# A change to a kernel

A Trainium2 kernel in Tile. Each change is traced through the code before it is run; then its result is given, and at the end why.

## The inputs

From the reference program:

~~~python
D_MODEL = 1024
BATCH = 1
SEQ = 256
DEPTH = 2
N_MIXERS = 2
N_HGRN_LAYERS = (DEPTH + 1) // 2
N_DSA_LAYERS = DEPTH // 2
HGRN_EXPAND = 128
HGRN_HEADS = D_MODEL // HGRN_EXPAND
HGRN_DK = HGRN_EXPAND
HGRN_DV = D_MODEL // HGRN_HEADS
HGRN_CHUNK = 32
ATT_HEADS = 16
ATT_HEAD_DIM = D_MODEL // ATT_HEADS
ATT_KV_HEADS = 2
ATT_GROUP = ATT_HEADS // ATT_KV_HEADS
IDX_HEADS = 8
IDX_HEAD_DIM = 64
TOPK_MAX = 256
Q_BLOCK = 128
DSA_SPLITS = (ATT_HEADS * ATT_HEAD_DIM, ATT_KV_HEADS * ATT_HEAD_DIM, ATT_KV_HEADS * ATT_HEAD_DIM,
              IDX_HEADS * IDX_HEAD_DIM, IDX_HEAD_DIM, IDX_HEADS)
DSA_IN_WIDTH = sum(DSA_SPLITS)
REL_BUCKETS = 32
REL_MAX_DIST = 128
D_FF = 2816
CONV_WIDTH = 3
EPS = 1e-6
NEG_BIG = -1e30
TINY = 1e-30
N_EVEN = (DEPTH + 1) // 2
N_ODD = DEPTH // 2
N_NORMS = 6
D_FF_2 = ((8 * D_MODEL // 3 + 127) // 128) * 128
FFN_RES = 0.5
SB_HEADS = 8
SB_HEAD_DIM = 64
SB_WIDTH = SB_HEADS * SB_HEAD_DIM
SB_BLOCK = 128
CONV_CH = D_MODEL // 2
def setup_inputs(seed=0):
    out = dict(first_inputs(seed))
    for name, value in second_inputs(seed + 1).items():
        if name != "x":
            out[name + "_2"] = value
    return out
def setup_inputs(seed=0):
    import zlib
    import numpy as np
    out = dict(_drawn_inputs(seed))
    spreads = {}
    factors = {'gla_b_gate_2': 8.0}
    for name, (base, spread) in spreads.items():
        noise = np.random.default_rng([zlib.crc32(name.encode()), seed]).standard_normal(out[name].shape)
        drawn = base * np.exp(spread * noise) if base else spread * noise
        out[name] = __import__('jax').numpy.asarray(drawn.astype(out[name].dtype))
    for name, factor in factors.items():
        out[name] = (out[name] * factor).astype(out[name].dtype)
    return out
~~~

## The kernel

This version passes the check below. Parts that the changes do not touch are left out, as marked.

~~~python
from contextlib import ExitStack
import numpy as np
import concourse.bass as bass
import concourse.tile as tile
from concourse import mybir
from concourse._compat import with_exitstack
F32 = mybir.dt.float32
F32R = mybir.dt.float32r
I32 = mybir.dt.int32
AF = mybir.ActivationFunctionType
OP = mybir.AluOpType
AX = mybir.AxisListType
PSUM = bass.MemoryType.PSUM
D = 1024
T = 256
# ... lines 16 to 26 left out
def _param_cols():
    off = 0
    for name, n in (
# ... lines 30 to 32 left out
        ("conv_dw_w_2", 124), ("conv_dw_b_2", 4), ("conv_ln_g_2", 4), ("conv_ln_b_2", 4),
# ... lines 34 to 39 left out
class Weights:
    def __init__(self, nc, ctx, tc, chunks, raw_bufs=3, bufs=4, ahead=3):
        self.nc = nc
        self.chunks = chunks
        self.raw_pool = ctx.enter_context(tc.tile_pool(name="wraw", bufs=raw_bufs))
        self.pool = ctx.enter_context(tc.tile_pool(name="wsplit", bufs=bufs))
        self.raw_bufs = raw_bufs
        self.ahead = ahead
        self.raw = {}
# ... lines 49 to 52 left out
        self.pool_cols = 0
# ... lines 54 to 58 left out
            t = self.raw_pool.tile([128, CW], F32, tag="raw", name=f"raw{c}")
# ... lines 60 to 62 left out
    def _queue(self):
# ... lines 64 to 67 left out
        while self.n_raw <= c:
            self._load()
        hi = self.pool.tile([128, CW], F32R, tag="whi", name=f"whi{c}")
        lo = self.pool.tile([128, CW], F32R, tag="wlo", name=f"wlo{c}")
        self.out[c] = (hi, lo)
        for i in range(2):
            self.pieces.append((c, i))
    def _low(self):
        if not self.open:
            return
        (c, i, pool_cols), self.open = self.open, None
        nc = self.nc
        hi, lo = self.out[c]
        raw = self.raw[c]
        n = self.chunks[c].shape[-1] // 2
        a = i * n
        if pool_cols and n > pool_cols:
            b = a + pool_cols
            nc.gpsimd.tensor_tensor(lo[:, a:b], raw[:, a:b], hi[:, a:b].bitcast(F32), OP.subtract)
            a = b
        b = (i + 1) * n
        nc.vector.tensor_tensor(lo[:, a:b], raw[:, a:b], hi[:, a:b].bitcast(F32), OP.subtract)
        if i == 1:
            self.raw.pop(c)
            self._load()
    def piece(self):
        if not self.pieces:
            return
        self._low()
        c, i = self.pieces.pop(0)
        n = self.chunks[c].shape[-1] // 2
        s = slice(i * n, (i + 1) * n)
        self.nc.scalar.activation(self.out[c][0][:, s], self.raw[c][:, s], AF.Copy)
        self.open = (c, i, self.pool_cols)
    def flush(self, low=False):
        while self.pieces:
            self.piece()
        if low:
            self._low()
    def catch_up(self):
        while self.pieces and self.pieces[0][0] <= self.pos + 1:
            self.piece()
        self._low()
    def start(self):
        for c in range(self.raw_bufs):
            t = self.raw[c] = self.raw_pool.tile([128, CW], F32, tag="raw", name=f"raw{c}")
            for s in (slice(0, CW // 2), slice(CW // 2, CW)) if c == 0 else (slice(0, CW),):
                self.nc.sync.dma_start(t[:, s], self.chunks[c][:, s])
                yield
        self.n_raw = self.raw_bufs
    def get(self):
        c = self.pos
        self.pos += 1
        while self.n_split <= c:
            self._queue()
        while self.pieces and self.pieces[0][0] <= c:
            self.piece()
        if self.open and self.open[0] <= c:
            self._low()
        self._queue()
        return self.out.pop(c)
@with_exitstack
def kernel_body(ctx: ExitStack, tc: tile.TileContext, a: dict, out: bass.AP, stop=None, dbg=None):
    nc = tc.nc
    ctx.enter_context(tc.manual_schedule())
    V, S, G, PE = nc.vector, nc.scalar, nc.gpsimd, nc.tensor
# ... lines 134 to 140 stand in the diff
        w = a[name]
        for i in idx:
            w = w[i]
        for c in range(w.shape[0]):
            chunks.append(w[c])
    add("hgrn_in"); add("hgrn_out")
    add("up", 0); add("down", 0)
    add("dsa_in"); add("dsa_v"); add("dsa_q"); add("dsa_out")
    add("up", 1); add("down", 1)
    for l in range(2):
        add("f1_in", l); add("f1_out", l)
        if l == 0:
            add("hyb_in"); add("hyb_out")
        else:
            add("gla_g"); add("gla_in"); add("gla_out")
        add("f2_in", l); add("f2_out", l)
    hT = st.tile([128, NK, T], F32, name="hT")
    xh = st.tile([128, NK, T], F32R, name="xh")
    xl = st.tile([128, NK, T], F32R, name="xl")
    par = cp.tile([128, NPAR], F32, name="par")
    W = Weights(nc, ctx, tc, chunks)
    start = W.start()
    nc.sync.dma_start(par[:, :8], a["par"][:, :8])
    next(start)
    for b in range(0, NK, 2):
        nc.sync.dma_start(hT[:, b:b + 2], a["x"][:, b:b + 2])
    next(start)
    next(start)
    nc.sync.dma_start(par[:, 8:], a["par"][:, 8:])
    ident = cp.tile([128, 128], F32, name="ident")
    nc.sync.dma_start(ident, a["ident"])
    for _ in start:
        pass
    W._queue()
    ones = cp.tile([128, 128], F32, name="ones")
    V.memset(ones, 1.0)
    def pcol(name, i=0, n=1):
        o = PARAMS[name][0] + i
        return par[:, o:o + n]
    g2 = cp.tile([128, 96], F32, name="g2")
    def post_gain(l, i):
        return g2[:, (l * 6 + i) * 8:(l * 6 + i + 1) * 8]
    class Stat:
        def __init__(self):
            self.n = 0
        def add(self, src, last=False, scale=1.0):
            if self.n == 0:
                self.acc = sm.tile([128, T], F32, tag="acc", name="acc", bufs=2)
                self.parts = [self.acc]
                S.activation(self.acc, src, AF.Square, scale=scale)
            else:
                sq = sm.tile([128, T], F32, tag="sq", name="sq", bufs=3)
                S.activation(sq, src, AF.Square, scale=scale)
                if last:
                    self.parts.append(sq)
                else:
                    G.tensor_tensor(self.acc, self.acc, sq, OP.add)
            self.n += 1
        def all(self, src, buf):
# ... lines 200 to 203 left out
            G.tensor_tensor(buf[:, 0:2], buf[:, 0:2], buf[:, 2:4], OP.add)
# ... lines 205 to 207 left out
        def sums(self):
            pss = [axp.tile([128, 512], F32, tag="ax", name="ps_st") for _ in range(2)]
# ... lines 210 to 228 left out
        if diag:
            dg = sm.tile([128, 2, 128], F32, tag="dg2", name="dg2", bufs=2)
            for i in range(w):
                c = slice(i, i + 1)
                V.tensor_scalar(t["u"][:, c], t["t"][:, c], t["r"][:, c], 1.5, OP.mult, OP.add)
            for i in range(w):
                c = slice(i, i + 1)
                V.tensor_scalar(dg[:, i], ident, t["u"][:, c], t["z"][:, c], OP.mult, OP.mult)
            V.tensor_tensor(t["y"], t["u"], t["z"], OP.mult)
            return t["y"], dg
        V.tensor_tensor(t["u"], t["t"], t["r"], OP.mult)
        V.scalar_tensor_tensor(t["y"], t["u"], 1.5, t["z"], OP.add, OP.mult)
        return t["y"]
    def spread(dg):
        ps = axp.tile([128, 512], F32, tag="ax", name="ps_sp")
        for tt in range(2):
            PE.matmul(ps[:, tt * 128:(tt + 1) * 128], ones, dg[:, tt], start=True, stop=True)
        return ps[:, :T]
    def spread_copy(ps):
        rb = sm.tile([128, T], F32, tag="rb", name="rb", bufs=2)
        S.activation(rb, ps, AF.Copy)
        return rb
    class Scale:
        def __init__(self, stat, begun=None, by_block=False):
            self.stat, self.begun, self.by_block = stat, begun, by_block
        def find(self):
            self.stat.finish()
            self.y = self.stat.y
        def found(self):
            self.rb = spread_copy(spread(self.stat.dg))
    class FinalScale:
        def __init__(self, stat, stat2, norm):
            self.stat, self.stat2, self.norm = stat, stat2, norm
            self.begun, self.by_block = None, False
        def find(self):
            self.stat.finish()
            r = self.stat.y
            t = sm.tile([128, 2], F32, tag="rr", name="rr", bufs=1)
            for i, ps in enumerate(self.stat2.sums()):
                V.tensor_scalar(t[:, i:i + 1], ps, r[:, i:i + 1], r[:, i:i + 1], OP.mult, OP.mult)
            y = rstd([t], 2, D)
            self.y = sm.tile([128, 2], F32, tag="ry", name="ry", bufs=1)
            V.tensor_tensor(self.y, y, r, OP.mult)
            self.dg = sm.tile([128, 2, 128], F32, tag="dg2", name="dg2", bufs=2)
            for i in range(2):
                V.tensor_scalar(self.dg[:, i], ident, self.y[:, i:i + 1], None, OP.mult)
        def found(self):
            self.rb = spread_copy(spread(self.dg))
            rp = spread(self.stat.dg)
            for i in range(NK):
                V.scalar_tensor_tensor(hT[:, i], hT[:, i], self.norm[:, i:i + 1], rp, OP.mult, OP.mult)
    def split_x(kb, gain):
        S.activation(xh[:, kb], hT[:, kb], AF.Copy, scale=gain[:, kb:kb + 1])
        V.scalar_tensor_tensor(xl[:, kb], hT[:, kb], gain[:, kb:kb + 1], xh[:, kb].bitcast(F32), OP.mult, OP.subtract)
# ... lines 283 to 290 stand in the diff
        def work(b, ps):
            g = evac(b, ps[:, 0]) if single else evac(b - 1, ps)
            if lag:
                next(g)
                for _ in range(2):
                    if b < nch * tiles // nk - 1:
                        W.piece()
                    step(behind)
                behind.append(g)
            else:
                for _ in g:
                    W.piece()
        c0 = 0
        if first or lead:
            slow = first and first.by_block
            c0 = min(nch, 2) if nk * 2 == tiles else 1
            nb = tiles * c0 // nk
            b0 = 0
            ws, pss = [], []
            if first and first.begun:
                w, t, joined = first.begun
                later.append([3, joined])
                ws, pss, b0 = [w], [t], 1
            while len(ws) < c0:
                ws.append(W.get())
            while 2 * len(pss) < nb:
                pss.append(mm_tile())
            early = first and not first.begun and not slow
            order = [(k, b, q) for q in ((0, 2), (1,)) for k in range(nk) for b in range(b0, nb)]
            if slow:
                order = [(k, b, (0, 2, 1)) for b in range(nb) for k in range(nk)]
            for k, b, q in order:
                if early and b == b0 and q == (1,) and k in (0, 6):
                    (first.found if k else first.find)()
                c, j = divmod(b * nk + k, tiles)
                for qq in q:
                    PE.matmul(pss[b // 2][:, b % 2], ws[c][qq == 2][:, j * 128:(j + 1) * 128], (ml if qq == 1 else mh)[:, k],
                              start=k == 0 and qq == 0 and (b % 2 == 0 or b == b0),
                              stop=k == nk - 1 and qq == 1 and (b % 2 == 1 or b == nb - 1))
            W.catch_up()
            if first:
                if not early:
                    later.extend(([1, first.find], [3, first.found]))
            for i, t in enumerate(pss):
                b = 2 * i + (not single)
                later.append([(1 if early else 3) + i, lambda b=b, t=t: work(b, t)])
        for c in range(c0, nch):
            hi, lo = W.get()
            if last:
                W.flush(low=True)
            for n, (j, q) in enumerate((j, q) for j in range(tiles) for q in (0, 1, 2)):
                b, k = divmod(c * tiles + j, nk)
                if k == 0 and q == 0 and (single or b % 2 == 0):
                    ps = mm_tile()
                PE.matmul(ps[:, 0 if single else b % 2], (lo if q == 2 else hi)[:, j * 128:(j + 1) * 128], (ml if q == 1 else mh)[:, k],
                          start=k == 0 and q == 0, stop=k == nk - 1 and q == 2)
                if n % 12 == 11:
                    tick()
                if k == nk - 1 and q == 2 and (single or b % 2 == 1):
                    work(b, ps)
                if n % 24 == 23:
# ... lines 352 to 359 stand in the diff
            hi, lo = W.get()
            kk, half = divmod(c, 2)
            if c == 2:
                drain(sides)
                evac, finish = after()
            if c == 2 or kk and gain is None:
                W.pool_cols = 512
                W.flush(low=True)
            for j in range(16):
                b, k = divmod(j, 4)
                b += half * 4
                o = pss[b // 2][:, b % 2]
                w = slice(j * 128, (j + 1) * 128)
                PE.matmul(o, hi[:, w], oh[kk][:, k], start=kk == 0 and k == 0 and b % 2 == 0, stop=False)
                PE.matmul(o, hi[:, w], ol[kk][:, k], start=False, stop=False)
                PE.matmul(o, lo[:, w], oh[kk][:, k], start=False, stop=kk == 1 and k == 3 and b % 2 == 1)
                if k == 3:
                    step(sides)
                    if not kk and gain is not None:
                        split_x(b, gain)
                    if kk and b % 2:
                        for _ in evac(b - 1, pss[b // 2]):
                            pass
            if c < 2:
                W.flush(low=c == 1)
        return finish()
    later = []
    def tick():
        for x in list(later):
            x[0] -= 1
            if x[0] <= 0:
                later.remove(x)
                x[1]()
    def run_a(nch, evac, sides=()):
        for c in range(nch):
            hi, lo = W.get()
            ps = mm_tile()
            for tt in range(2):
                o = ps[:, tt]
                for k in range(NK):
                    w = slice(k * 256, (k + 1) * 256)
                    x = slice(tt * 128, (tt + 1) * 128)
                    PE.matmul(o, xh[:, k, x], hi[:, w], start=k == 0, stop=False)
                    PE.matmul(o, xh[:, k, x], lo[:, w], start=False, stop=False)
                    PE.matmul(o, xl[:, k, x], hi[:, w], start=False, stop=k == NK - 1)
                    if k % 4 == 3:
                        tick()
                if tt == 1:
                    for _ in evac(c, ps):
                        W.piece()
                step(sides)
            W.flush()
    def step(sides):
        for s in list(sides):
            if next(s, "end") == "end":
                sides.remove(s)
    def drain(sides):
        while sides:
            step(sides)
    def staggered(gens):
        live = []
        gens = list(gens)
        while gens or live:
            if gens:
                live.append(gens.pop(0))
            for g in list(live):
                if next(g, "end") == "end":
                    live.remove(g)
            yield
    def alternate(gens):
        gens = list(gens)
        while gens:
            g = gens.pop(0)
            if next(g, "end") != "end":
                gens.append(g)
# ... lines 435 to 439 left out
    def after_plain(gain, pool):
        stat = Stat()
        def evac(b, ps):
# ... lines 443 to 446 left out
            for i, _ in bs:
                split_x(i, gain)
            for i, _ in bs:
# ... lines 450 to 452 left out
    def new_x(gain, buf, update, update_g, begun):
# ... lines 454 to 457 left out
        def lo(b):
            for i in (b, b + 1):
                V.scalar_tensor_tensor(xl[:, i], hT[:, i], gain[:, i:i + 1], xh[:, i].bitcast(F32), OP.mult, OP.subtract)
        def lo_g(b):
            hg = sm.tile([128, 2, T], F32, tag="hg2", name="hg", bufs=1)
            for i in (b, b + 1):
                S.activation(hg[:, i - b], hT[:, i], AF.Copy, scale=gain[:, i:i + 1])
            G.tensor_tensor(xl[:, b:b + 2], hg, xh[:, b:b + 2].bitcast(F32), OP.subtract)
        update_g(6)
        update(0)
        hi(0)
        update(2)
        hi(2)
        lo_g(2)
        update(4)
        hi(4)
        lo(0)
        hi(6)
        lo(4)
        lo(6)
        stat.all(hT, buf)
        return Scale(stat, begun)
    def after_norm(post, gain, pool, split=True):
        stat = Stat()
        fg = pool.tile([128, NK, T], F32, name="fg")
        if gain is not None:
            bh = pool.tile([128, NK, T], F32R, name="bh")
            bl = pool.tile([128, NK, T], F32R, name="bl")
            pg = sm.tile([128, NK], F32, tag="pg", name="pg", bufs=2)
            V.tensor_tensor(pg, post, gain, OP.mult)
        rest = []
        def parts(bs):
            if gain is not None:
                for i, p in bs:
                    V.scalar_tensor_tensor(bl[:, i], p, pg[:, i:i + 1], bh[:, i].bitcast(F32), OP.mult, OP.subtract)
            for i, p in bs:
                V.tensor_scalar(fg[:, i], p, post[:, i:i + 1], None, OP.mult)
        def evac(b, ps):
            if b == 0:
                warm_sqrt()
            bs = blocks(b, ps)
            for i, p in bs:
                stat.add(p, last=i == NK - 1)
            if gain is not None:
                for i, p in bs:
                    S.activation(bh[:, i], p, AF.Copy, scale=pg[:, i:i + 1])
            if bs[-1][0] < NK - 1:
                parts(bs)
            else:
                rest.append(lambda: parts(bs))
            yield
            if gain is not None and split:
                for i in ((0, 1), (2,), (3,), (4,), (5,), (6,), (7,), ())[b]:
                    split_x(i, gain)
# ... lines 512 to 517 stand in the diff
                    for k in range(NK):
                        c = slice(k * 128, (k + 1) * 128)
                        PE.matmul(o, w[0][:, c], mh[:, k], start=k == 0, stop=False)
                        PE.matmul(o, w[1][:, c], mh[:, k], start=False, stop=False)
                        PE.matmul(o, w[0][:, c], ml[:, k], start=False, stop=k == NK - 1)
                        if o is not psb and k == 2:
                            stat.finish()
                            rest[0]()
                        if o is psb and k == 0:
                            rp = spread(stat.dg)
            else:
                rest[0]()
                stat.finish()
                rp = spread(stat.dg)
            V.tensor_tensor(fg[:, 0], fg[:, 0], rp, OP.mult)
            rb = spread_copy(rp)
            def update(b, e=V, r=rp, n=2):
                for c in range(b, b + 2, n):
                    s = slice(c, c + n)
                    if c or b:
                        e.tensor_tensor(fg[:, s], fg[:, s], bc(r, n), OP.mult)
                    e.tensor_tensor(hT[:, s], hT[:, s], fg[:, s], OP.add)
                    if gain is None:
                        nc.sync.dma_start(out[:, s], hT[:, s])
            if gain is None:
                update(6, G, rb)
                update(0, n=1)
                update(2)
                update(4)
                return
            def joined():
                t = sm.tile([128, T], F32, tag="hg", name="hg", bufs=1)
                V.tensor_tensor(t, psb, rb, OP.mult)
                V.tensor_tensor(psa[:, 0], psa[:, 0], t, OP.add)
            return new_x(gain, fg, lambda b: update(b, n=1 if b == 0 else 2), lambda b: update(b, G, rb), (w, psa, joined))
        return evac, finish
    def after_final(norm, gain, pool):
        stat, stat2 = Stat(), Stat()
        ng = sm.tile([128, NK], F32, tag="pg", name="pg", bufs=2)
        V.tensor_tensor(ng, norm, gain, OP.mult)
        def evac(b, ps):
            if b == 0:
                warm_sqrt()
            V.tensor_tensor(hT[:, b], ps, hT[:, b], OP.add)
            split_x(b, ng)
            stat.add(hT[:, b], last=b == NK - 1)
            stat2.add(hT[:, b], last=b == NK - 1, scale=norm[:, b:b + 1])
            yield
        return evac, lambda: FinalScale(stat, stat2, norm)
    def ffn(r, after, conv=None):
        with tc.tile_pool(name="ffn", bufs=1, reuse_waits="tile") as fp, ExitStack() as up:
            ft = up.enter_context(tc.tile_pool(name="fft", bufs=2, reuse_waits="tile"))
            hh = fp.tile([128, NF, T], F32R, name="hh")
            hl = fp.tile([128, NF, T], F32R, name="hl")
            if conv is not None:
                us = [ft.tile([128, 2, T + 2], F32, name=f"u{i}", bufs=1) for i in range(3)]
                for u in us:
                    G.memset(u[:, :, 0:2], 0.0)
            def evac_conv(b, ps):
                j = b // 2
                u = us[j % 3]
                def w(i, k):
                    return pcol("ffn_conv_w", (conv * 3 + k) * 2 * NF + i * NF + j)
                V.tensor_tensor(u[:, :, 2:], ps, bc(r.rb, 2), OP.mult)
                for i in range(2):
                    S.activation(ps[:, i], u[:, i, 2:], AF.Identity, bias=pcol("ffn_conv_b", conv * 2 * NF + i * NF + j), scale=w(i, 2))
# ... lines 584 to 592 left out
                G.tensor_tensor(s, s, y[:, 1], OP.mult)
                split2(hh[:, j], hl[:, j], s, G)
            def evac_glu(b, ps):
# ... lines 596 to 601 left out
                G.tensor_tensor(s, s, u[:, 1], OP.mult)
                yield
                split2(hh[:, j], hl[:, j], s, G)
            W.pool_cols = 0
            run_b(22, NK, xh, xl, evac_glu if conv is None else evac_conv, first=r, lag=conv is not None)
            up.close()
            W.pool_cols = 0
# ... lines 609 to 611 left out
    def decay_levels(Ft, QE, KE, nh, lmask, AT, ready):
        while not ready():
# ... lines 614 to 625 left out
        for li, m in enumerate(LEVELS):
# ... lines 627 to 638 left out
            G.tensor_tensor(k4[:, :, 0], k4[:, :, 0], fo.to_broadcast([128, nh * nb, m]), OP.mult)
            V.tensor_tensor(q4[:, :, 1], q4[:, :, 1], fe.to_broadcast([128, nh * nb, m]), OP.mult)
            if m < 64:
                G.tensor_tensor(fo, fo, fe, OP.mult)
# ... lines 643 to 653 left out
    def decay_out(pool, heads, dv, I, gain, Gt, oh, ol, gated):
# ... lines 655 to 660 left out
        for i, (h, at) in enumerate(heads):
# ... lines 662 to 682 left out
        while not gated():
# ... lines 684 to 702 left out
    def hgrn(r, after):
        W.pool_cols = POOL['hgrn']
        with ExitStack() as ctx2:
            p = ctx2.enter_context(tc.tile_pool(name="hg", bufs=1, reuse_waits="tile"))
# ... lines 707 to 711 left out
            s = pcol("hgrn_lower_bounds", 0, 8)
# ... lines 713 to 718 left out
            I = p.tile([128, 2, D], F32, name="I")
# ... lines 720 to 722 left out
            lv = [ctx2.enter_context(ExitStack()) for _ in range(2)]
            for i in (1, 0):
                lp = lv[i].enter_context(tc.tile_pool(name=f"hgl{i}", bufs=1, reuse_waits="tile"))
# ... lines 726 to 738 left out
            def evac_q(b, ps):
                V.tensor_tensor(Q[b // 4][:, b % 4:b % 4 + 2], ps, bc(r.rb, 2), OP.mult)
                done.append(b)
                yield
            def evac_g(b, ps):
# ... lines 744 to 747 left out
                done.append(b + 10)
            done = []
            oh, ol = [None] * 2, [None] * 2
            def half(i):
                yield from decay_levels(Ft[i], Q[i], K[i], 4, lmask, AT[i], lambda: 4 * i + 2 in done)
                if i == 0:
                    lv[0].close()
                    pool.append(ctx2.enter_context(tc.tile_pool(name="hgo", bufs=1, reuse_waits="tile")))
                while not pool or 8 not in done:
# ... lines 757 to 761 left out
                for u in (0, 2):
                    hs = [(4 * i + h, AT[i][:, h]) for h in (u, u + 1)]
                    us.append(decay_out(po, hs, 128, I, pcol("hgrn_gate_norm"), Gt, oh[i][:, u:u + 2], ol[i][:, u:u + 2],
                                        lambda b=4 * i + u: b + 10 in done))
                yield from staggered(us)
                done.append(20 + i)
# ... lines 768 to 774 left out
            done.append(8)
            run_b(4, NK, xh, xl, evac_g, sides=sides)
            while 20 not in done:
                step(sides)
            return run_o(oh, ol, lambda: after(pool[0]), sides)
    def dsa(r, after):
        W.pool_cols = POOL['dsa']
        with tc.tile_pool(name="ds", bufs=1, reuse_waits="tile") as p, \
                tc.tile_pool(name="dsd", bufs=1, space=bass.MemoryType.DRAM) as dp:
# ... lines 784 to 794 left out
            cq = ch.enter_context(tc.tile_pool(name="dsc", bufs=1, reuse_waits="tile"))
# ... lines 796 to 819 left out
            def evac_q(b, ps):
                V.tensor_tensor(qT[:, b:b + 2], ps, bc(r.rb, 2), OP.mult)
                ready.append(b // 2)
                yield
            def choose():
                sc = p.tile([128, 384], F32, name="sc")
                for tt, h0, nh in ((0, 0, 8), (1, 0, 4), (1, 4, 4)):
                    n = (tt + 1) * 128
                    dst = sc[:, tt * 128:tt * 128 + n]
                    pss = [axp.tile([128, 512], F32, tag="ax", name="ps_ix") for _ in range(2)]
# ... lines 830 to 854 left out
                for u in range(8):
                    for lo, n in ((0, 128), (128, 256)):
                        d = bm[:, 2 * u:2 * u + 2, lo:lo + n]
                        G.tensor_tensor(d, d, bc(sc[:, lo:lo + n][:, ::-1], 2), OP.add)
                yield
            def heads(p):
                st = {}
                def logits(u):
                    pss = [axp.tile([128, 512], F32, tag="ax", name="ps_lg") for _ in range(2)]
# ... lines 864 to 901 left out
                def values(u):
# ... lines 903 to 911 left out
                    done.append(u)
                for n in range(11):
                    while n < 8 and n // 2 not in ready:
                        yield
                    for f, d in ((logits, 0), (turn, 2), (exps, 1), (turned, 2), (biased, 0), (values, 3)):
                        if 0 <= n - d < 8:
                            f(n - d)
                    yield
            def core():
                yield from choose()
                ch.close()
                with tc.tile_pool(name="dsh", bufs=1, reuse_waits="tile") as hp:
                    yield from heads(hp)
            ready = []
            done = []
            run_b(1, NK, xh, xl, evac_kw, first=r)
            run_b(2, NK, xh, xl, evac_scaled(qi, r))
            ps = axp.tile([128, 512], F32, tag="ax", name="ps_rb")
            PE.matmul(ps[0:32, :], rel, onehot, start=True, stop=True)
            bv = cq.tile([128, 512], F32, tag="rl", name="bv", bufs=2)[0:32]
            S.activation(bv, ps[0:32, :], AF.Copy)
            bd = dp.tile([32, 512], F32, name="bd")
            nc.scalar.dma_start(bd, bv)
            for lo, n in ((0, 128), (128, 256)):
                src = bass.AP(tensor=bd.tensor, offset=bd.offset, ap=[[1, 128], [512, 16], [1, n]])
                nc.scalar.dma_start(bm[:, :, lo:lo + n], src)
            sides = [core()]
            run_b(1, NK, xh, xl, evac_v, single=True, tiles=8, sides=sides)
            run_b(4, NK, xh, xl, evac_q, sides=sides)
            while 3 not in done:
                step(sides)
            return run_o(oh, ol, lambda: after(p), sides)
    def hyb(r, after, gain):
        W.pool_cols = POOL['hyb']
        with ExitStack() as ctx2:
            po = ctx2.enter_context(tc.tile_pool(name="hyo", bufs=1, reuse_waits="tile"))
            oh = [po.tile([128, 4, T], F32R, name=f"oh{i}") for i in range(2)]
            ol = [po.tile([128, 4, T], F32R, name=f"ol{i}") for i in range(2)]
            parts = ctx2.enter_context(ExitStack())
            p = parts.enter_context(tc.tile_pool(name="hy", bufs=1, reuse_waits="tile"))
            tri = p.tile([128, 128], F32, name="tri")
            nc.scalar.dma_start(tri, a["tri"])
            sbm = p.tile([128, 384], F32, name="sbm")
            nc.scalar.dma_start(sbm, a["sb_mask"])
            PAD = 30
            c = p.tile([128, 4, T + PAD], F32, name="c")
            G.memset(c[:, :, 0:PAD], 0.0)
            qT = p.tile([128, 4, T], F32, name="qT")
            kT = p.tile([128, 4, T], F32, name="kT")
            vt = p.tile([128, 2, 512], F32, name="vt")
            cv = p.tile([128, 4, T], F32, name="cv")
            cg = p.tile([128, 4, T], F32, name="cg")
            def evac_u(b, ps):
                t = p.tile([128, 2, T], F32, tag="ut", name="ut", bufs=2)
                V.tensor_tensor(t, ps, bc(r.rb, 2), OP.mult)
                yield
# ... lines 968 to 982 stand in the diff
                    if k == 0:
                        S.activation(cg[:, j], x, AF.Copy, scale=w)
                    else:
                        t = p.tile([128, T], F32, tag="tp", name="tp", bufs=4)
                        S.activation(t, x, AF.Copy, scale=w)
                        G.tensor_tensor(cg[:, j], cg[:, j], t, OP.add)
                for jj in (0, 2):
                    while jj + 1 not in conv_ready:
# ... lines 991 to 996 stand in the diff
                            tap_v(*dv.pop(0))
                        for _ in range(-(-len(gv) // n)):
# ... lines 999 to 1006 stand in the diff
                V.tensor_tensor(s, s, cv[:, 3], OP.add)
                while 3 not in done:
                    yield
                ps = axp.tile([128, 512], F32, tag="ax", name="ps_mu")
                PE.matmul(ps[:, :T], ones, s, start=True, stop=True)
                stat = Stat()
                for j in range(4):
                    V.scalar_tensor_tensor(cv[:, j], ps[:, :T], -1.0 / 512, cv[:, j], OP.mult, OP.add)
                    stat.add(cv[:, j], last=j == 3)
                yield
                stat.finish(512)
                yield
                rc = spread_copy(spread(stat.dg))
                V.tensor_tensor(cv, cv, bc(rc, 4), OP.mult)
                for j in range(4):
                    S.activation(cv[:, j], cv[:, j], AF.Silu, bias=pcol("conv_ln_b_2", j), scale=pcol("conv_ln_g_2", j))
                split2(oh[1], ol[1], cv)
                yield
            def heads():
                z, e, q, o = {}, {}, {}, {}
                def scores(h):
                    c = slice(h % 2 * 64, h % 2 * 64 + 64)
                    q[h] = ps = axp.tile([128, 512], F32, tag="ax", name="ps_z")
                    PE.matmul(ps[:, 0:256], kT[c, h // 2, 0:128], qT[c, h // 2], start=True, stop=True)
                    PE.matmul(ps[:, 256:384], kT[c, h // 2, 128:256], qT[c, h // 2, 128:256], start=True, stop=True)
                def masked(h):
                    z[h] = p.tile([128, 384], F32, tag="z", name="z", bufs=5)
                    e[h] = p.tile([128, 384], F32, tag="e", name="e", bufs=3)
                    V.scalar_tensor_tensor(z[h], q.pop(h)[:, :384], 0.125, sbm, OP.mult, OP.add)
                def log1p(h):
                    S.activation(e[h], z[h], AF.Abs)
                    S.activation(e[h], e[h], AF.Exp, scale=-1.0)
                    S.activation(e[h], e[h], AF.Ln, bias=1.0)
                def softplus(h):
                    V.scalar_tensor_tensor(e[h], z[h], 0.0, e[h], OP.max, OP.add)
                def suffix(h):
                    L = e.pop(h)
                    q[h] = ps = axp.tile([128, 512], F32, tag="ax", name="ps_sf")
                    PE.matmul(ps[:, 0:256], tri, L[:, 0:256], start=True, stop=False)
                    PE.matmul(ps[:, 128:256], ones, L[:, 256:384], start=False, stop=True)
                    PE.matmul(ps[:, 256:384], tri, L[:, 256:384], start=True, stop=True)
                def rest(h):
                    V.tensor_tensor(z[h], z[h], q.pop(h)[:, :384], OP.subtract)
                def exp(h):
                    S.activation(z[h], z[h], AF.Exp)
                def values(h):
                    if h % 2 == 0:
                        o[0] = axp.tile([128, 512], F32, tag="ax", name="ps_sv")
                    w = z.pop(h)
                    ps = o[0][h % 2 * 64:h % 2 * 64 + 64, 0:256]
                    d = slice(h * 64, (h + 1) * 64)
                    PE.matmul(ps, vt[:, 0, d], w[:, 0:256], start=True, stop=False)
                    PE.matmul(ps[:, 128:256], vt[:, 1, d], w[:, 256:384], start=False, stop=True)
                def split(h):
                    if h % 2:
                        split2(oh[0][:, h // 2], ol[0][:, h // 2], o[0][:, :T])
                        done.append(h // 2)
                for n in range(12):
                    while n < 8 and n // 2 not in ready:
                        yield
                    if n == 0:
                        S.preload_act_table_set("natural_log_exp_and_others")
                    for f, d in ((values, 4), (suffix, 2), (scores, 0), (log1p, 1), (exp, 3),
                                 (rest, 2), (masked, 0), (softplus, 1), (split, 4)):
                        if 0 <= n - d < 8:
                            f(n - d)
                    yield
            def evac_kq(b, ps):
                dst, c = (kT, qT)[b // 2 % 2], b // 4 * 2
                V.tensor_tensor(dst[:, c:c + 2], ps, bc(r.rb, 2), OP.mult)
                if dst is qT:
                    ready.extend((c, c + 1))
                yield
            ready, done, conv_ready = [], [], []
            sides = [dw()]
# ... lines 1082 to 1090 stand in the diff
                return after(ctx2.enter_context(tc.tile_pool(name="hyf", bufs=1, reuse_waits="tile")), split=False)
            return run_o(oh, ol, behind, sides, gain)
    def gla(r, after, gain):
        W.pool_cols = POOL['gla']
        with ExitStack() as ctx2:
            po = ctx2.enter_context(tc.tile_pool(name="glp", bufs=1, reuse_waits="tile"))
            oh = [po.tile([128, 4, T], F32R, name=f"oh{i}") for i in range(2)]
            ol = [po.tile([128, 4, T], F32R, name=f"ol{i}") for i in range(2)]
            parts = ctx2.enter_context(ExitStack())
            p = parts.enter_context(tc.tile_pool(name="gl", bufs=1, reuse_waits="tile"))
            lmask = p.tile([128, 7 * 128], I32, name="lmask")
            nc.scalar.dma_start(lmask, a["lmask"])
            I = p.tile([128, 2, D], F32, name="I")
            Gt = p.tile([128, 8, T], F32, name="Gt")
            AT = [p.tile([128, 2, 384], F32, name=f"AT{i}") for i in range(2)]
            Ft = [p.tile([128, 2, T], F32, name=f"Ft{i}") for i in range(2)]
            Q = [p.tile([128, 2, T], F32, name=f"Q{i}") for i in range(2)]
            K = [p.tile([128, 2, T], F32, name=f"K{i}") for i in range(2)]
            gp = parts.enter_context(ExitStack())
            lp = gp.enter_context(tc.tile_pool(name="gll", bufs=1, reuse_waits="tile"))
            wg = lp.tile([32, 512], F32, name="wg")
            nc.scalar.dma_start(wg, a["gla_wg"])
            glr = lp.tile([128, T], F32, name="glr")
            def evac_g(b, ps):
                V.tensor_tensor(glr, ps, r.rb, OP.mult)
                done.append(40)
                yield
            def gates():
                while 40 not in done:
                    yield
                pss = [axp.tile([128, 512], F32, tag="ax", name="ps_g") for _ in range(2)]
                for j in range(4):
                    PE.matmul(pss[j // 2][:, j % 2 * T:(j % 2 + 1) * T], wg[:, j * 128:(j + 1) * 128], glr[0:32], start=True, stop=True)
                S.preload_act_table_set("natural_log_exp_and_others")
                z = [lp.tile([128, 2 * T], F32, name=f"gz{i}") for i in range(2)]
                e = [lp.tile([128, 2 * T], F32, name=f"ge{i}") for i in range(2)]
                for j in range(4):
                    c = slice(j % 2 * T, (j % 2 + 1) * T)
                    S.activation(z[j // 2][:, c], pss[j // 2][:, c], AF.Identity, bias=pcol("gla_b_gate_2", j))
                yield
                for i in range(2):
                    V.scalar_tensor_tensor(e[i], z[i], -1.0, z[i], OP.mult, OP.min)
                for i in range(2):
                    S.activation(e[i], e[i], AF.Exp)
                    S.activation(e[i], e[i], AF.Ln, bias=1.0)
                yield
                for i in range(2):
                    V.scalar_tensor_tensor(z[i], z[i], 0.0, e[i], OP.min, OP.subtract)
                    S.activation(Ft[i].rearrange("p a b -> p (a b)"), z[i], AF.Exp, scale=1.0 / 16)
                yield
                done.append(41)
                gp.close()
                pool.append(parts.enter_context(tc.tile_pool(name="glo", bufs=1, reuse_waits="tile")))
            def evac_qk(b, ps):
# ... lines 1145 to 1147 left out
                else:
                    V.scalar_tensor_tensor(Q[i], ps, float(128 ** -0.5), bc(r.rb, 2), OP.mult, OP.mult)
                    done.append(i)
                yield
            def evac_r(b, ps):
# ... lines 1153 to 1156 left out
                done.append(b + 10)
            done = []
            pool = []
            def half(i):
                yield from decay_levels(Ft[i], Q[i], K[i], 2, lmask, AT[i], lambda: i in done and 41 in done)
                while 8 not in done:
                    yield
                us = []
                for u in range(2):
                    h = 2 * i + u
                    us.append(decay_out(pool[0], [(h, AT[i][:, u])], 256, I, pcol("gla_norm_g_2", 0, 2), Gt,
                                        oh[i][:, 2 * u:2 * u + 2], ol[i][:, 2 * u:2 * u + 2], lambda h=h: 2 * h + 10 in done))
                yield from staggered(us)
                done.append(20 + i)
# ... lines 1171 to 1174 left out
            done.append(8)
            run_b(4, NK, xh, xl, evac_r, sides=sides)
            while 20 not in done:
                step(sides)
            def behind():
                parts.close()
                return after(ctx2.enter_context(tc.tile_pool(name="glf", bufs=1, reuse_waits="tile")), split=False)
            return run_o(oh, ol, behind, sides, gain)
    gain = pcol("attn_norm", 0, 8)
    W.piece()
    W._low()
    for b in range(NK):
        split_x(b, gain)
    W.flush(low=True)
    W._queue()
    W.flush(low=True)
# ... lines 1191 to 1193 left out
    W._queue()
    W.flush(low=True)
    V.tensor_copy(g2, pcol("norm_g_2", 0, 96))
# ... lines 1197 to 1200 left out
    ng = [[pcol("norm_g_2", (l * 6 + i) * 8, 8) for i in range(6)] for l in range(2)]
# ... lines 1202 to 1207 left out
    phases = [
        lambda r: hgrn(r, plain(pcol("ffn_norm", 0, 8))),
        lambda r: ffn(r, plain(pcol("attn_norm", 8, 8)), conv=0),
        lambda r: dsa(r, plain(pcol("ffn_norm", 8, 8))),
        lambda r: ffn(r, final(pcol("final_norm", 0, 8), ng[0][0]), conv=1),
# ... lines 1213 to 1315 left out
~~~

## The check

Each version is built for the chip and then run in the instruction-level simulator with its race detector on. The run must end, and the outputs must be finite and agree with the reference within bounds. A version can fail by a data race, a semaphore race, a deadlock, NaN or inf, wrong values, a read of memory that it has not written, or a refusal by the build. The simulator fills memory that was never written with NaN and refuses most reads of bytes that still belong to an earlier tile. Tile gives a tile its slot at its first write; tiles of one tag take their slots in the order in which the code first writes them, while other ready work may be reordered; a deadlock over slots is found when the kernel is built. The race detector takes semaphore waits and drains, with what follows from them, as order. Queue order serves between TensorE's matmuls and transposes, except in the row-tile case below; on another engine it does not order a compute instruction's write after an earlier compute instruction's read, whatever the distance. It also counts as data races, when nothing orders them, two engines on one PSUM bank and 32-partition quadrant, reads included; two matmuls from different row tiles of one tiling mode into one bank and quadrant; and two Pool instructions in which different Q7 cores both read or both write the same 16 partitions, the cores being counted from each operand's start partition. A wait on an engine's compute instruction covers its earlier compute instructions. Most reads of SBUF or PSUM bytes last written under another tensor's name are refused, padding included.

## Change 1, to the kernel above

~~~diff
--- before.py
+++ after.py
@@ -134,7 +134,7 @@
     cp = ctx.enter_context(tc.tile_pool(name="const", bufs=1))
     st = ctx.enter_context(tc.tile_pool(name="state", bufs=1))
     sm = ctx.enter_context(tc.tile_pool(name="small", bufs=3))
-    mmp = ctx.enter_context(tc.tile_pool(name="mm", bufs=4, space=PSUM))
+    mmp = [ctx.enter_context(tc.tile_pool(name=f"mm{i}", bufs=2, space=PSUM)) for i in range(2)]
     axp = ctx.enter_context(tc.tile_pool(name="ax", bufs=4, space=PSUM))
     chunks = []
     def add(name, *idx):
@@ -283,8 +283,11 @@
     def split2(hi, lo, src, eng=None):
         S.activation(hi, src, AF.Copy)
         (eng or V).tensor_tensor(lo, src, hi.bitcast(F32), OP.subtract)
+    lent = [0, 1]
     def mm_tile():
-        return mmp.tile([128, 2, T], F32, tag="mm", name="mm")
+        i = lent.pop(0)
+        lent.append(i)
+        return mmp[i].tile([128, 2, T], F32, tag="mm", name="mm")
     def run_b(nch, nk, mh, ml, evac, sides=(), single=False, first=None, tiles=16, last=False, lead=False, lag=False):
         ps = None
         behind = []
@@ -352,8 +355,9 @@
                     step(sides)
             if not lag or c < nch - 1:
                 W.flush()
-        drain(behind)
-        W.flush()
+        if lag:
+            drain(behind)
+            W.flush()
     def run_o(oh, ol, after, sides=(), gain=None):
         pss = [mm_tile() for _ in range(4)]
         for c in range(4):
@@ -512,6 +516,7 @@
         def finish():
             if gain is not None:
                 w = W.get()
+                lent.sort()
                 psa = mm_tile()
                 psb = axp.tile([128, 512], F32, tag="ax", name="ps_b")[:, :T]
                 for o, mh, ml in ((psa[:, 0], xh, xl), (psb, bh, bl)):
@@ -968,15 +973,16 @@
                 S.activation(t[:, 1], t[:, 1], AF.Sigmoid)
                 G.tensor_tensor(c[:, b // 2, PAD:], t[:, 0], t[:, 1], OP.mult)
                 conv_ready.append(b // 2)
-            NP, SN = (13, 13, 13, 13), (11, 11, 11, 11)
+            NP, SN = (14, 14, 14, 14), (11, 11, 11, 11)
             def dw():
+                pv = []
                 def tap_v(j, k):
                     w = pcol("conv_dw_w_2", k * 4 + j)
                     x = c[:, j, k:k + T]
                     if k == NP[j]:
-                        V.tensor_scalar(cv[:, j], x, w, pcol("conv_dw_b_2", j), OP.mult, OP.add)
+                        V.tensor_scalar(pv[j % 2][:, j // 2], x, w, pcol("conv_dw_b_2", j), OP.mult, OP.add)
                     else:
-                        V.scalar_tensor_tensor(cv[:, j], x, w, cv[:, j], OP.mult, OP.add)
+                        V.scalar_tensor_tensor(pv[j % 2][:, j // 2], x, w, pv[j % 2][:, j // 2], OP.mult, OP.add)
                 def tap_g(j, k):
                     w = pcol("conv_dw_w_2", k * 4 + j)
                     x = c[:, j, k:k + T]
@@ -991,6 +997,9 @@
                         yield
                     dv = [(j, k) for k in range(NP[jj], 31) for j in (jj, jj + 1)]
                     gv = [(j, k) for k in range(NP[jj]) for j in (jj, jj + 1)]
+                    if not pv:
+                        lent.remove(1)
+                        pv.extend(mmp[1].tile([128, 2, T], F32, tag="mm", name="cv") for _ in range(2))
                     n = SN[jj]
                     while dv or gv:
                         for _ in range(-(-len(dv) // n)):
@@ -999,8 +1008,9 @@
                             tap_g(*gv.pop(0))
                         n -= 1
                         yield
-                for j in range(4):
-                    G.tensor_tensor(cv[:, j], cv[:, j], cg[:, j], OP.add)
+                    for j in (jj, jj + 1):
+                        V.tensor_tensor(cv[:, j], pv[j % 2][:, j // 2], cg[:, j], OP.add)
+                lent.append(1)
                 s = p.tile([128, T], F32, name="cs")
                 V.tensor_tensor(s, cv[:, 0], cv[:, 1], OP.add)
                 V.tensor_tensor(s, s, cv[:, 2], OP.add)
@@ -1082,9 +1092,9 @@
             run_b(4, NK, xh, xl, evac_u, first=r, sides=sides)
             run_a(2, evac_tok(vt, r), sides)
             sides.insert(0, heads())
-            W.pool_cols = 256
+            W.pool_cols = 384
             run_b(4, NK, xh, xl, evac_kq, sides=sides)
-            while 3 not in done:
+            while 3 not in done or 1 not in lent:
                 step(sides)
             def behind():
                 parts.close()
~~~

### Trace

1. The hunks, in order.
- `mmp` (one PSUM pool, 4 bufs) becomes two pools `mm0` and `mm1`, 2 bufs each, tag `mm`.
- `mm_tile` rotates `lent = [0, 1]` to choose the pool.
- At the end of `run_b`, `drain(behind)` and `W.flush()` run only when `lag`.
- `finish` of `after_norm` sorts `lent` before `psa`.
- `NP` goes from 13 to 14; `tap_v` accumulates in `pv[j % 2][:, j // 2]`.
- `dw` takes both `mm1` slots at its first use.
- `cv = pv + cg` moves to V, inside the `jj` loop, and `lent.append(1)` follows.
- `W.pool_cols` goes from 256 to 384; the wait loop adds `1 not in lent`.

2. Bank space. A `[128, 2, 256]` F32 tile is 2048 bytes per partition, one bank. 2 + 2 + 4 (`ax`) = 8 banks, which is all that the Trainium skill's PSUM page gives a partition. It fits as before.

3. Rotation. With both pools present, tiles go 0,1,0,1 and each pool has two slots. Tile n therefore waits for tile n-4, the distance of the old pool. `run_o` asks for four tiles, two from each pool, so `lent` must hold both; step 9 returns to this.

4. `lent.sort()`. At `finish`, the last tile n-1 still has unissued readers: `rest.append(lambda: parts(bs))` runs only at `k == 2` of `psa`'s matmuls. Could `psa` wait for that tile? If n-1 lies in pool 1, `psa` in pool 0 takes n-4's slot. If n-1 lies in pool 0, the older tile there is n-3. Either has all its `evac` instructions issued, since `parts` runs at once for every block before the last. PE does not wait on a later V instruction.

5. Removed `drain`/`flush`. Without `lag`, `behind` is never appended to. Where `c0 < nch`, the loop has already run `W.flush()`. Where `c0 == nch`, as in `run_b(1, NK, xh, xl, evac_kw, first=r)`, the tail flush is lost. `W.catch_up()` has split everything up to `pos + 1` and called `_low`. Anything left is split at the latest by the `get` that returns it, whose `while self.pieces and self.pieces[0][0] <= c` precedes its return. Raw tiles: chunks up to `pos + 1` have been lowered, so loads have run past the chunk queued next. No chunk is returned unsplit.

6. The loan of pool 1. Can V's first write to `pv` wait on a tile whose evacuation comes later on V? That would deadlock, so the first `run_b` of `hyb` is run by hand.
- After the sort `psa` is pool 0; `lent = [1, 0]`.
- `first.begun`: `pss = [psa]`; `c0 = 2`, `nb = 4`, so one more `mm_tile`, pool 1; `lent = [0, 1]`.
- `later` holds joined at 3, find at 1, found at 3, work(1) at 3, work(3) at 4.
- c = 2, n = 0: b = 4, `ps` from pool 0; `lent = [1, 0]`.
- n = 11: find. n = 23: `dw` starts and yields, since 1 is not in `conv_ready`.
- n = 35: joined, found, work(1), which runs `evac_u(0)`: `conv_ready` gets 0.
- n = 47: the fourth tick runs work(3), i.e. `evac_u(2)`: `conv_ready` gets 1. Then `work(5, ps)` runs. Only after that does `if n % 24 == 23` step `dw`.
- `dw` runs `lent.remove(1)`, leaving `[0]`, and requests two tiles of `mm1`.

At that moment the pool-1 tile `pss[1]` has its only read, `V.tensor_tensor(t, ps, bc(r.rb, 2), OP.mult)`, already issued. The other slot belongs to the preceding ffn, whose readers, `rest` included, are out. Both first writes wait only on earlier instructions.

7. Running on pool 0 alone. c = 3 takes the slot of `psa`, evacuated by work(1). `run_a` and `evac_kq` issue each tile's evacuation right after its last matmul, so tile n waits on tile n-2, already issued. V's tap instructions wait on `c` (G) and on V itself, not on later matmuls. `dw`'s `ps_mu` uses `ax`. This costs overlap but makes no cycle.

8. The taps. For jj = 0, `dv` has 34 entries (k 14..30, two channels) and `gv` 28. With n = 11, V pops 4, then 3 on each of the ten later trips, ending at 0 at n = 1. G pops 3,3,3,3,3,3,2,2,2,2,2 = 28. Neither reaches n = 0. `k == NP[j]` = 14 is the first V tap and writes without reading, so each half is written under the name `cv` before its first read; `cg` starts at k = 0. Taps 0..13 and 14..30 cover 31. j = 0,1 use half 0 of the two tiles and j = 2,3 half 1: four distinct regions.

Operand legality: `scalar_tensor_tensor` reads x from SBUF and one tensor from PSUM. The Trainium skill's PSUM page allows one PSUM tensor input to VectorE, and 4-byte writes. The closing add also has one PSUM input and sits on V; GpSimd, which cannot reach PSUM, no longer does it. S and G touch only `cg`, so V alone uses those two banks. The add's need of `cg` from G is a tracked dependency, and all of `gv` has been issued when the inner loop ends. `cv` in SBUF is first written by these adds, all four before `cv[:, 3]` is read.

9. Return of the loan. `lent.append(1)` follows the last `pv` read. `while 3 not in done or 1 not in lent` steps both generators: `dw` needs 22 trips and has nothing blocking it, since `conv_ready` 3 came at the end of the first `run_b`; `heads` has all `ready` entries after `evac_kq`. So the loop ends, `lent` is `[0, 1]`, and `run_o` gets pools 0,1,0,1. Its matmuls in pool 1 wait on V reads already issued. Stale sums? `start=kk == 0 and k == 0 and b % 2 == 0` clears the bank's bits before the odd block, and V writes do not set them, so the first pass overwrites.

10. `pool_cols = 384`: `_low` splits at `a + 384` when `n > pool_cols`, G writing the first part of `lo` and V the remainder, disjoint columns covering the half. `piece` records the value with the chunk, so no chunk mixes the two settings.

11. Weighing. The riskiest new access is V's first write of the borrowed `mm1` tiles, which could have closed a cycle with an unissued evacuation. It is closed by work(3) and `work(5, ps)` preceding `step(sides)` at n = 47, and by `lent.sort()` putting the b = 4 tile into pool 0. No surviving fault appears in the printed lines; the forecast is a pass, with residual doubt in the lines left out.

Verdict before the run: it passes the check (chance of passing: 84 in 100).

### Result

The version passed the check.

## Why change 1 passed

A near version deadlocked:

~~~text
DeadlockException: Deadlock detected!
Tile mm_11035 (needed by I-11163, InstMatmult from kernel.py::377) is waiting for a slot of tag 'mm' (without tag= or offset=, a tile's tag is its name) of pool 'mm0' (bufs=2); all of that tag's slots are held by mm_11033, mm_11034.
Tile whi146_11231 (needed by I-11242, InstActivation from kernel.py::100) is waiting for a slot of tag 'whi' of pool 'wsplit' (bufs=4); all of that tag's slots are held by whi142_10655, whi143_10764, whi144_11037, whi145_11161.
[cut]
~~~

From that version to this one:

~~~diff
--- before.py
+++ after.py
@@ -517,4 +517,5 @@
             if gain is not None:
                 w = W.get()
+                lent.sort()
                 psa = mm_tile()
                 psb = axp.tile([128, 512], F32, tag="ax", name="ps_b")[:, :T]
@@ -973,5 +974,5 @@
                 G.tensor_tensor(c[:, b // 2, PAD:], t[:, 0], t[:, 1], OP.mult)
                 conv_ready.append(b // 2)
-            NP, SN = (12, 12, 12, 12), (11, 11, 11, 11)
+            NP, SN = (14, 14, 14, 14), (11, 11, 11, 11)
             def dw():
                 pv = []
@@ -980,7 +981,7 @@
                     x = c[:, j, k:k + T]
                     if k == NP[j]:
-                        V.tensor_scalar(pv[j // 2][:, j % 2], x, w, pcol("conv_dw_b_2", j), OP.mult, OP.add)
+                        V.tensor_scalar(pv[j % 2][:, j // 2], x, w, pcol("conv_dw_b_2", j), OP.mult, OP.add)
                     else:
-                        V.scalar_tensor_tensor(pv[j // 2][:, j % 2], x, w, pv[j // 2][:, j % 2], OP.mult, OP.add)
+                        V.scalar_tensor_tensor(pv[j % 2][:, j // 2], x, w, pv[j % 2][:, j // 2], OP.mult, OP.add)
                 def tap_g(j, k):
                     w = pcol("conv_dw_w_2", k * 4 + j)
@@ -999,5 +1000,5 @@
                     if not pv:
                         lent.remove(1)
-                    pv.append(mmp[1].tile([128, 2, T], F32, tag="mm", name="cv"))
+                        pv.extend(mmp[1].tile([128, 2, T], F32, tag="mm", name="cv") for _ in range(2))
                     n = SN[jj]
                     while dv or gv:
@@ -1008,5 +1009,6 @@
                         n -= 1
                         yield
-                    V.tensor_tensor(cv[:, jj:jj + 2], pv[jj // 2], cg[:, jj:jj + 2], OP.add)
+                    for j in (jj, jj + 1):
+                        V.tensor_tensor(cv[:, j], pv[j % 2][:, j // 2], cg[:, j], OP.add)
                 lent.append(1)
                 s = p.tile([128, T], F32, name="cs")
@@ -1091,7 +1093,7 @@
             run_a(2, evac_tok(vt, r), sides)
             sides.insert(0, heads())
-            W.pool_cols = 256
+            W.pool_cols = 384
             run_b(4, NK, xh, xl, evac_kq, sides=sides)
-            while 3 not in done:
+            while 3 not in done or 1 not in lent:
                 step(sides)
             def behind():
~~~

The place where it could most easily break is the hand-back of pool `mm1`. `run_o` opens with `pss = [mm_tile() for _ in range(4)]` and keeps all four tiles live through accumulation, so `lent` must hold both pools by then.

`lent.append(1)` runs only when `dw` resumes after its last trip. `dw` has 11 + 11 trips. Its first step, at n = 23 of c = 2 of the first `run_b`, only finds 1 missing from `conv_ready` and is not counted. It then gets one step at the end of c = 2, two at c = 3, four in `run_a` and eight in the `evac_kq` `run_b`: 15. `heads` then has n = 5 to 11 left, seven steps, and on the seventh `done` gets 3 while `dw` takes trip 22. The append needs step 23. `while 3 not in done or 1 not in lent` supplies it.

The near version stopped at `while 3 not in done`, so `lent` was `[0]` and all four tiles came from `mm0`, which has two slots. The message agrees: mm_11033 and mm_11034 hold `mm0`, consecutive mm_11035 waits for a slot, and whi144_11037 is the next chunk. The stuck `whi` slots likely follow from the stalled matmul. The deciding rule is from the code and the message: four live tiles do not fit in two slots. No program resulted. The pass says nothing about a chip.

The trace in hindsight. The forecast was right. Step 9 decided it: it tied `run_o`'s four tiles to both pools and quoted `while 3 not in done or 1 not in lent`. It did not count that without the added condition `dw` stops one step short, at 22 of the 23 needed. Step 10 gave one wrong reason: `self.open = (c, i, self.pool_cols)` records the value with a half chunk, not with a chunk, so it does not keep a chunk from mixing two settings. This is harmless, because each half is split by its own value into disjoint columns. Step 11 ranked V's first write of the borrowed tiles as riskiest; the near run shows the hand-back was the tight place. The result settles the doubt over the loan and the lost tail flush for this run of the simulator. Steps 5 and 6 leaned on lines left out, such as parts of `_load` and `_queue` and the end of `ffn`, which is the doubt that step 11 kept.

To carry over. When a generator borrows a tile pool and gives it back after its last trip, count its steps up to the next code that needs several live tiles from that pool, including the extra resume after the final yield.
